# A change to a kernel

A Trainium2 kernel in raw Bass. Each change is traced through the code before it is run; then its result is given, and at the end why.

## The inputs

From the reference program:

~~~python
D_MODEL = 1024
BATCH = 1
SEQ = 1024
DEPTH = 1
DEC_BATCH = 8
DEC_SEQ = 1
PAST_LEN = 512
PAGE_SIZE = 128
N_HEADS = 8
HEAD_DIM = 64
D_ATTN = N_HEADS * 2 * HEAD_DIM
POOL_WINDOWS = (2, 4, 8, 16)
N_POOL_GROUPS = len(POOL_WINDOWS)
D_POOL = D_MODEL // 2
POOL_GROUP = D_POOL // N_POOL_GROUPS
POOL_BUF = max(POOL_WINDOWS) - 1
D_FF = 4 * D_MODEL
ROPE_THETA = 10000.0
Q_BLOCK = 128
RMS_EPS = 1e-6
SUBLN_EPS = 1e-5
NEG_INF = -1e30
OFF_Q = D_POOL
OFF_K = OFF_Q + D_ATTN
OFF_V = OFF_K + D_ATTN
OFF_G = OFF_V + D_ATTN
D_IN = OFF_G + 2 * D_MODEL
kernel_name = 'hybrid_pool_diffattn_decode_step'
_drawn_inputs = setup_inputs
def setup_inputs(seed: int = 0) -> dict:
    key = jax.random.key(seed)
    ks = jax.random.split(key, 24)
    f32 = jnp.float32
    def nrm(k, shape, scale):
        return jax.random.normal(k, shape, f32) * scale
    n_pages = PAST_LEN // PAGE_SIZE
    n_pool_pages = (DEC_BATCH * n_pages * 5) // 4
    page_table = jax.random.permutation(ks[5], n_pool_pages)[:DEC_BATCH * n_pages]
    page_table = page_table.reshape(DEC_BATCH, n_pages).astype(jnp.int32)
    return {
        'x_prompt': nrm(ks[0], (BATCH, SEQ, D_MODEL), 1.0),
        'x_sample': nrm(ks[1], (DEC_BATCH, DEC_SEQ, D_MODEL), 1.0),
        'state_pool': nrm(ks[2], (DEPTH, DEC_BATCH, POOL_BUF, D_POOL), 1.0),
        'cache_k': nrm(ks[3], (DEPTH, n_pool_pages, PAGE_SIZE, N_HEADS, 2 * HEAD_DIM), 1.0),
        'cache_v': nrm(ks[4], (DEPTH, n_pool_pages, PAGE_SIZE, N_HEADS, 2 * HEAD_DIM), 1.0),
        'page_table': page_table,
        'g_mix': 1.0 + nrm(ks[6], (DEPTH, D_MODEL), 0.05),
        'w_in': nrm(ks[7], (DEPTH, D_MODEL, D_IN), D_MODEL ** -0.5),
        'w_pool_grp': nrm(ks[8], (DEPTH, N_POOL_GROUPS, POOL_GROUP, POOL_GROUP), POOL_GROUP ** -0.5),
        'pool_scale': 1.0 + nrm(ks[9], (DEPTH, D_POOL), 0.1),
        'w_pool_proj': nrm(ks[10], (DEPTH, D_POOL, D_MODEL), D_POOL ** -0.5),
        'lambda_q1': nrm(ks[11], (DEPTH, HEAD_DIM), 0.1),
        'lambda_k1': nrm(ks[12], (DEPTH, HEAD_DIM), 0.1),
        'lambda_q2': nrm(ks[13], (DEPTH, HEAD_DIM), 0.1),
        'lambda_k2': nrm(ks[14], (DEPTH, HEAD_DIM), 0.1),
        'g_subln': 1.0 + nrm(ks[15], (DEPTH, 2 * HEAD_DIM), 0.05),
        'w_attn_proj': nrm(ks[16], (DEPTH, D_ATTN, D_MODEL), D_ATTN ** -0.5),
        'w_o': nrm(ks[17], (DEPTH, D_MODEL, D_MODEL), D_MODEL ** -0.5),
        'g_mlp': 1.0 + nrm(ks[18], (DEPTH, D_MODEL), 0.05),
        'w_up': nrm(ks[19], (DEPTH, D_MODEL, D_FF), D_MODEL ** -0.5),
        'w_down': nrm(ks[20], (DEPTH, D_FF, D_MODEL), D_FF ** -0.5),
        'g_final': 1.0 + nrm(ks[21], (D_MODEL,), 0.05),
    }
def setup_inputs(seed=0):
    import zlib
    import numpy as np
    out = dict(_drawn_inputs(seed))
    spreads = {}
    factors = {'lambda_k2': 3.796, 'g_subln': 2.8}
    for name, (base, spread) in spreads.items():
        noise = np.random.default_rng([zlib.crc32(name.encode()), seed]).standard_normal(out[name].shape)
        drawn = base * np.exp(spread * noise) if base else spread * noise
        out[name] = __import__('jax').numpy.asarray(drawn.astype(out[name].dtype))
    for name, factor in factors.items():
        out[name] = (out[name] * factor).astype(out[name].dtype)
    return out
~~~

## The kernel

This version passes the check below. Parts that the changes do not touch are left out, as marked.

~~~python
from contextlib import ExitStack
import concourse.bass as bass
from concourse import mybir
ALU = mybir.AluOpType
ACT = mybir.ActivationFunctionType
AX_X = mybir.AxisListType.X
F32 = mybir.dt.float32
F32R = mybir.dt.float32r
BF16 = mybir.dt.bfloat16
P = 128
D = 1024
KT = D // P
SEQ = 1024
DEC = 8
TOK = SEQ + DEC
NTT = SEQ // P
NCH = 3
CH = TOK // NCH
HEADS = 8
# ... lines 20 to 22 left out
FF = 4 * D
# ... lines 24 to 26 left out
BUF = 15
PAD = BUF + 1
PAGES = 4
PAST = PAGES * P
OFF_Q = D_POOL
OFF_K = OFF_Q + D
OFF_V = OFF_K + D
OFF_G = OFF_V + D
SCALE = HD ** -0.5
RMS_EPS = 1e-6
SUBLN_EPS = 1e-5
LAM_INIT = 0.8 - 0.6
ROUNDS = [0, 1, 2, 3, 4, 6, 8, 10, 12]
W_QKV = 4 * HEADS
RAW_QKV = 16 * HEADS
PART_A = [("u", 0), ("u", 1), ("gate", 6), ("grp", 0), ("u", 2), ("gate", 7), ("grp", 1), ("u", 3), ("grp", 2),
          ("gate", 0), ("grp", 3), ("pool", 0), ("gate", 1), ("pool", 1), ("gate", 2), ("pool", 2), ("gate", 3), ("pool", 3),
          ("gate", 4), ("pool", 4), ("gate", 5), ("pool", 5), ("pool", 6), ("pool", 7)] + [("ga", n) for n in range(KT)]
# ... lines 45 to 52 stand in the diff
KH = KT // 2
NH = TOK // 2
CW = NH // 2
W_BLOCKS = 7
GROUP = 2 * W_BLOCKS + KT
BLOCKS = FG * GROUP
WQ = 4
LOW_ROW = 4 * DEC
def need(eng, sem, value):
    if isinstance(value, int) and value <= 0:
        return
    eng.wait_ge(sem, value)
def decoder_layer(nc, ins, outs):
    (x_prompt, x_sample, state_pool, cache_k, cache_v, page_table, g_mix, w_in, w_pool_grp, pool_scale,
# ... lines 67 to 69 left out
    q_scr = nc.dram_tensor("q_sample_scratch", [DEC, D], F32, kind="Internal").ap()
    oT_scr = nc.dram_tensor("attention_out_scratch", [HEADS, P, SEQ], F32, kind="Internal").ap()
# ... lines 72 to 77 left out
    def put(name, shape, dtype, at=None):
        size = 1
        for n in shape[1:]:
            size *= n
        size *= 2 if dtype == BF16 else 4
        off = cursor[0] if at is None else at
        t = nc.alloc_sbuf_tensor_at(name, shape, dtype, offset=off)
        end = (off + size + 31) // 32 * 32
        if at is None:
            cursor[0] = end
        return t, end
    ident, _ = put("ident", [P, P], F32)
    identb, _ = put("identb", [P, P], BF16)
    mask, _ = put("mask", [P, P], BF16)
    stat, _ = put("stat", [P, 64], F32)
    cols, _ = put("cols", [P, 32], F32)
    nlam, _ = put("nlam", [P, 1], F32)
    half_neg, _ = put("half_neg", [P, 64], F32)
    ones, _ = put("ones", [P, P], F32)
    pages, _ = put("pages", [1, DEC * PAGES], mybir.dt.int32)
    base_h = cursor[0]
    h_hi, _ = put("h_hi", [P, KT, TOK], F32R)
    h_lo, _ = put("h_lo", [P, KT, TOK], F32R)
    w_raw, _ = put("w_raw", [P, 3, KT, P], F32)
    w_hi, _ = put("w_hi", [P, 3, KT, P], F32R)
    w_lo, _ = put("w_lo", [P, 3, KT, P], F32R)
    base = cursor[0]
    kv_st, _ = put("kv_st", [P, 2, NTT + 1, 2, P], F32)
    qs_st, _ = put("qs_st", [P, 2, P], F32)
    q_nat, _ = put("q_nat", [P, P], F32)
    qk_hi, _ = put("qk_hi", [P, 2, 2, SEQ], F32R)
    qk_lo, _ = put("qk_lo", [P, 2, 2, SEQ], F32R)
    v_hl, _ = put("v_hl", [P, 2, NTT, 2, P], F32R)
    rope_c, _ = put("rope_c", [P, NTT + 1, HD], F32)
    rope_s, _ = put("rope_s", [P, NTT + 1, HD], F32)
    rc, _ = put("rc", [P, 2 * P], F32)
    rs, _ = put("rs", [P, 2 * P], F32)
    sums, _ = put("sums", [P, NTT, 2], F32)
    rsum, _ = put("rsum", [P, NTT, 2], F32)
    mx, _ = put("mx", [P, 2, 2], F32)
    nbias, _ = put("nbias", [P, 2, 2], F32)
    ratio, _ = put("ratio", [P, 2], F32)
    ssq, _ = put("ssq", [P, 2, NTT], F32)
    o_var, _ = put("o_var", [P, NTT], F32)
    o_rstd, _ = put("o_rstd", [P, NTT], F32)
    junk, _ = put("junk", [P, P], F32)
    o_low, _ = put("o_low", [P, P], F32)
    over = cursor[0]
    prob, _ = put("prob", [P, 2, 2, SEQ], F32)
    aT_hi, _ = put("aT_hi", [P, SEQ], F32R)
    aT_lo, _ = put("aT_lo", [P, SEQ], F32R)
    o_st, _ = put("o_st", [P, 2, NTT, P], F32)
    oT_st, _ = put("oT_st", [P, SEQ], F32, (nc.sbuf_usable_end - 4 * SEQ) // 32 * 32)
    end_attn = cursor[0]
    x_in, a = put("x_in", [P, 3, D], F32, over)
    x_nrm, a = put("x_nrm", [P, 2, D], F32, a)
    g_bc, a = put("g_bc", [P, D], F32, a)
    x_junk, a = put("x_junk", [P, D], F32, a)
    lam_in, a = put("lam_in", [P, 4, HD], F32, a)
    lam_pr, a = put("lam_pr", [P, 2, HD], F32, a)
    mask_in, a = put("mask_in", [P, P], F32, a)
    assert a <= end_attn
# ... lines 140 to 151 stand in the diff
    pl_lo, a = put("pl_lo", [P, TOK], F32R, a)
    assert a <= r4 - 4 * D
    merged, _ = put("merged", [P, KT, TOK], F32, r3)
    gx, _ = put("gx", [P, KT, TOK], F32, r3)
    ff_lo, a = put("ff_lo", [P, KH, TOK], F32R, r3)
    ff_hi, _ = put("ff_hi", [P, KH, TOK], F32R, a)
    ff_raw, _ = put("ff_raw", [P, KH, TOK], F32, r3)
    y_hi, a = put("y_hi", [P, NG, TOK], F32R, r4)
    y_lo, a = put("y_lo", [P, NG, TOK], F32R, a)
    smp_q, _ = put("smp_q", [P, D], F32, tmp)
    smp_k, _ = put("smp_k", [P, D], F32, r4 - 4 * D)
    smp_v, _ = put("smp_v", [P, D], F32, r4 + 2 * NG * TOK * 4 - 4 * TOK)
    ga_sig, _ = put("ga_sig", [P, KT, TOK], F32, r4)
    o_hi = nc.alloc_sbuf_tensor_at("o_hi", [P, HEADS, TOK], F32R, offset=base_h + full)
    mg_hi = nc.alloc_sbuf_tensor_at("mg_hi", [P, KT, TOK], F32R, offset=base_h)
    mg_lo, _ = put("mg_lo", [P, KT, TOK], F32R, r4)
    q_bc = [put("q_bc0", [P, D], F32, slot2[1])[0], put("q_bc1", [P, D], F32, slot2[2])[0]]
# ... lines 169 to 175 left out
    h_smp, _ = put("h_samples", [P, KT, LOW_ROW + DEC], F32R, a)
# ... lines 177 to 181 left out
    sc_all, a = put("sc_all", [P, PAGES, P], F32, a)
    z_smp, _ = put("z_smp", [P, 3 * P], F32, a)
    sm_w, a = put("sm_w", [P, PAST], F32, a)
    a_all, a = put("a_all", [P, PAGES, DEC * HEADS], F32, a)
# ... lines 186 to 196 left out
    x_smp, _ = put("x_smp", [P, D], F32, slot2[0])
# ... lines 198 to 201 left out
    sq_sum, _ = put("sq_sum", [P, TOK], F32, tmp)
    diag, a = put("diag", [P, NTT + 1, P], F32, a)
    assert a <= nc.sbuf_usable_end
    r_bc, _ = put("r_bc", [P, TOK], F32, tmp)
# ... lines 206 to 215 left out
    late = [t + full // 2 for t in early]
    c_b11 = combo("b11", [base_h + full])
    c_t1 = combo("t1", [base_h + full + full // 2])
    c_t2 = combo("t2", [early[0], late[0]])
    c_b22 = combo("b22", [early[1], late[1]])
    c_t3 = combo("t3", [early[2], late[2]])
    c_b21 = combo("b21", [early[3], late[3]])
    w0 = base_h + 2 * full
# ... lines 224 to 240 left out
    gf_bc, a = put("gf_bc", [P, D], F32, gf_at)
    y_st, _ = put("y_st", [P, NTT, D], F32, base_h)
    y_sst, a = put("y_sst", [P, 2, D], F32, t0)
    y_junk, a = put("y_junk", [P, D], F32, a)
    assert a <= gf_at
    assert a <= nc.sbuf_usable_end
    with ExitStack() as ctx:
# ... lines 248 to 252 left out
        def sem(name):
            return ctx.enter_context(nc.semaphore(name))
# ... lines 255 to 267 left out
        s_s, s_mx, s_nb, s_exp = sem("scores_ready"), sem("max_ready"), sem("bias_ready"), sem("exp_ready")
        s_rsum, s_ratio, s_a = sem("rsum_ready"), sem("ratio_ready"), sem("weights_ready")
        s_at, s_athi, s_atlo = sem("wT_ready"), sem("wT_hi_ready"), sem("wT_lo_ready")
        s_o, s_ol, s_oe, s_oq = sem("o_ready"), sem("o_low_out"), sem("o_out"), sem("o_squares")
        s_ovar, s_orstd, s_on = sem("o_var"), sem("o_rstd"), sem("o_normed")
        s_ont, s_one, s_ot = sem("onT_ready"), sem("onT_out"), sem("oT_stored")
        s_kv = [sem(f"kv_stored{i}") for i in range(2)]
        s_ones, s_tile, s_free = sem("ones_ready"), sem("product_ready"), [sem(f"product_out{i}") for i in range(2)]
        s_in2, s_smp, s_state, s_gf = sem("pool_consts_in"), sem("samples_in"), sem("state_in"), sem("g_final_in")
        s_pg = [sem(f"pages_in{i}") for i in range(2)]
        s_xin = [sem(f"x_cols_in{i}") for i in range(2)]
        s_xs = sem("x_samples_in")
# ... lines 280 to 285 stand in the diff
        s_win, s_pooled, s_plhi, s_pllo, s_yhi = [sem(n) for n in ("window", "pooled", "pl_hi", "pl_lo", "y_hi")]
        s_tail, s_tailc, s_wghi, s_wglo = [sem(n) for n in ("tailT", "tail_out", "wg_hi", "wg_lo")]
        s_own, s_vt, s_vtc = sem("own_steps"), sem("vT_ready"), sem("vT_out")
        s_prod, s_kred, s_sct, s_soft, s_sexp = [sem(n) for n in ("k_products", "k_sums", "scoresT", "soft_steps",
                                                                  "sample_exp")]
        s_sela, s_vout, s_v, s_osq, s_oss, s_osv, s_osr, s_osmp = [sem(n) for n in (
            "sel_weights", "v_out", "v_ready", "os_steps", "os_sum", "os_var", "os_rstd", "os_ready")]
        s_hread = sem("h_low_read")
        s_ohi, s_olo, s_addm, s_mghi, s_mglo = [sem(n) for n in ("o_hi", "o_lo", "merged_added", "mg_hi", "mg_lo")]
        s_xt, s_xc, s_sqr, s_sqs = sem("xT_ready"), sem("xT_out"), sem("x1_squares"), sem("squares_added")
        s_n2, s_v2, s_r2 = [sem(n) for n in ("n2_sum", "n2_var", "n2_rstd")]
# ... lines 297 to 310 left out
        def n_rounds(i):
            return 1 if i < 4 else 2
        N_CONST = 16 * 10
        def first_h_bank(t, r):
            return ps[:, 2 + 2 * (t % 2) + r]
        def first_z(t):
            return ps[:, (0, 7)[t % 2]]
        def z_of(hp, t):
            if hp == 0:
                return first_z(t)
            return ps[:, 3] if t in (1, NTT) else bank_z
# ... lines 322 to 328 stand in the diff
            w = a_all[:, g:g + n, bass.ds(b * HEADS, HEADS)]
            return part, part, w.unsqueeze(3).to_broadcast([P, n, HEADS, P])
        SET = (3, 0)
        def psum_set(sp):
            return ps[:, SET[sp]:SET[sp] + NCH, 0:CH]
        def chunks(ap):
            return ap.rearrange("p (c n) -> p c n", c=NCH)
        def part_a():
            l = 0
            for s_, (kind, n) in enumerate(PART_A):
                yield s_, kind, n, (s_ // 2, s_ % 2, l // 2, l % 2)
                l += kind != "grp"
        def later(s_half, s_par):
            return s_half, s_par, s_half - NG // 2, s_par
        at = {(kind, n): t for s_, kind, n, t in part_a()}
        tile_at = [s_ for s_, kind, n, t in part_a() if kind != "grp"]
# ... lines 345 to 358 left out
        def quarters(slot):
            w = m_pair[slot]
            return w[:, 0:KH, 0:P], w[:, KH:KT, 0:P], w[:, 0:KH, P:2 * P], w[:, KH:KT, P:2 * P]
        def weight_source(k):
            g, i = divmod(k, GROUP)
            slot = raw_load(k) % 2
            if i >= 2 * W_BLOCKS:
                n = (i - 2 * W_BLOCKS) % KH
                return m_down[slot][:, :, n * P:(n + 1) * P]
            a11, a12, a21, a22 = quarters(slot)
# ... lines 369 to 387 left out
        def _(sp):
# ... lines 389 to 395 left out
            def load_qkv(h):
                need(sp, s_wlo, WQ * h)
                for j, off in enumerate((OFF_Q, OFF_K, OFF_V)):
                    sp.dma_start(w_raw[:, j], w_in0[:, :, bass.ds(h * P + off, P)]).then_inc(s_raw[j], 16)
            def store_kv(h, par):
# ... lines 401 to 407 left out
                sp.dma_start(q_scr[:, bass.ds(h * P, P)], qs_st[0:DEC, par]).then_inc(s_kv[par], 16)
            load_x(0)
            sp.dma_start(ident[:], c_ident).then_inc(s_ident, 16)
            sp.dma_start(g_bc[:], g_mix[0:1].to_broadcast([P, D])).then_inc(s_g, 16)
# ... lines 412 to 440 left out
            def load_mlp(n):
                g, i = divmod(n, 4)
                slot = n % 2
                if n >= 2:
                    last = up_block(g, i - 2, W_BLOCKS - 1) if i >= 2 else down_block(g - 1, KH * (i + 1) - 1)
                    sp.wait_ge(s_mlo, last + 1)
                if i < 2:
                    sp.dma_start(m_pair[slot][:], w_up0[:, :, bass.ds((2 * g + i) * 2 * P, 2 * P)]).then_inc(s_mraw[slot], 16)
                else:
                    sp.dma_start(m_down[slot][:], w_down0[:, bass.ds(g, 1), :, (i - 2) * KH * P:(i - 1) * KH * P].rearrange(
                        "p a k n -> p (a k) n")).then_inc(s_mraw[slot], 16)
            w_col = {"u": 0, "gate": OFF_G // P, "ga": OFF_G // P + KT}
            sources = [(w_pool, NG, n) if kind == "pool" else (w_in0, KT, n + w_col[kind])
                       for kind, n in PART_A if kind != "grp"]
            def load(lh, lp, src, kts, col):
# ... lines 456 to 470 stand in the diff
            sp.wait_ge(s_const, N_CONST)
            store_kv(HEADS - 2, 0)
            sp.wait_ge(s_wlo, W_QKV)
            load_a(0)
            load_a(1)
            sp.dma_start(wg_raw[:], w_pool_grp[0].rearrange("g c d -> c g d")).then_inc(s_in2, 16)
            sp.dma_start(inv_n[:], c_inv).then_inc(s_in2, 16)
            sp.dma_start(state[0:DEC * BUF], state_pool[0].rearrange("b r c -> (b r) c")).then_inc(s_state, 16)
            store_kv(HEADS - 1, 1)
            load_a(2)
            load_a(3)
            sp.dma_start(new_pool_s[0, :, 0:BUF - 1], state_pool[0, :, 1:BUF]).then_inc(s_out, 16)
            sp.wait_ge(s_one, 2 * HEADS)
            for s_ in s_kv:
                sp.wait_ge(s_, 80 * HEADS // 2)
            sp.dma_start(smp_q[0:DEC], q_scr).then_inc(s_smp, 16)
            sp.dma_start(smp_k[0:DEC], new_k_s[0, :, 0].rearrange("b h e -> b (h e)")).then_inc(s_smp, 16)
            sp.dma_start(smp_v[0:DEC], new_v_s[0, :, 0].rearrange("b h e -> b (h e)")).then_inc(s_smp, 16)
            load_keys(0)
            sp.wait_ge(s_ot, 16 * HEADS)
            sp.dma_start(sel[:], c_sel).then_inc(s_sel, 16)
            sp.dma_start(eye8[0:DEC], c_eye8).then_inc(s_sel, 16)
            load_keys(1)
            def store_tail():
# ... lines 495 to 508 stand in the diff
                sp.wait_ge(s_out, 48)
                sp.dma_start(x_smp[0:DEC], xs_).then_inc(s_xs, 16)
            before = -1
            for l in range(4, len(tile_at) + KT):
                freed = (tile_at + list(range(S_ATTN, S_OUT)))[l - 4]
# ... lines 514 to 531 stand in the diff
                    load(l // 2, l % 2, w_attn, KT, l - len(tile_at))
                before = freed
            for m in range(0, KT // 2):
                for par in range(2):
                    load((S_OUT - NG) // 2 + m, par, w_out, KT, 2 * m + par)
                    sp.wait_ge(s_xt, 2 * m + 1)
                    sp.dma_start(x_nat[par][:], xp[:, :, bass.ds((2 * m + par) * P, P)]).then_inc(s_xin[par], 16)
            last_out = out_tile(KT // 2 - 1, 1)
            sp.wait_ge(s_wlo, W_QKV + 2 * last_out[2] + last_out[3] + 1)
            load_mlp(0)
            tile_done(sp, last_out)
            for n in range(1, 4 * FG):
                load_mlp(n)
            sp.wait_ge(s_blk, up_block(FG - 1, 1, W_BLOCKS - 1) + 1)
            sp.dma_start(gf_bc[:], g_final.unsqueeze(0).to_broadcast([P, D])).then_inc(s_gf, 16)
# ... lines 547 to 555 left out
        def _(pe):
# ... lines 557 to 566 left out
            def project(hp, t, half):
                n = rows(t)
                bank = z_of(hp, t)
                if half == 0:
# ... lines 571 to 573 left out
                if hp and t == NTT:
                    if half == 0:
                        pe.wait_ge(s_hs, 2)
                    for kt in range(4 * half, 4 * half + 4):
# ... lines 578 to 585 left out
                    mm.then_inc(s_z if half == 1 else s_wq, 1)
                    return
                for kt in range(4 * half, 4 * half + 4):
# ... lines 589 to 593 left out
                if half == 1:
# ... lines 595 to 652 left out
            def product(t, a_hi, a_lo, kts, ready=None, r0=1, between=None, part=None, half_read=None,
                        read=None):
                sh, sp, lh, lp = t
                first, behind = part or (0, kts)
                if first == 0:
                    pe.wait_ge(s_wlo, W_QKV + 2 * lh + lp + 1)
                    need(pe, s_free[sp], sh)
                for kt in range(first, behind):
# ... lines 661 to 669 left out
            def passes(sp, wh, wl, ah, al, first, last):
                for m, (w, a) in enumerate(((wh, ah), (wh, al), (wl, ah))):
                    for c in range(NCH):
                        mm = pe.matmul(ps[:, SET[sp] + c, 0:CH], w, a[:, c * CH:(c + 1) * CH],
                                       start=(first and m == 0), stop=(last and m == 2))
# ... lines 675 to 741 left out
            u_tiles = [t for s_, kind, n, t in part_a() if kind == "u"]
            def first_product(first, behind):
                product(u_tiles[0], h_hi, h_lo, KT, part=(first, behind))
# ... lines 745 to 747 left out
            def last_head_out():
                out_transposes(last, 1, 0, (ps[:, 6], ps[:, 7]))
                out_transposes(last, 1, 1, (ps[:, 6], ps[:, 7]))
            def state_transposes():
# ... lines 752 to 767 left out
            def tail_transpose(g):
                tile_out(pe, at["u", g])
                n = BUF + DEC
                pe.transpose(bank_o[0:n, g * P:(g + 1) * P], up[:, PAD + TOK - n:PAD + TOK], ident[:]).then_inc(s_tail, 1)
            def score_transposes():
                pe.wait_ge(s_kred, DEC)
                pe.wait_ge(s_vtc, 1)
                for g in range(PAGES):
                    mm = pe.transpose(ps[:, 6, g * P:(g + 1) * P], sc_all[:, g], ident[:])
                mm.then_inc(s_sct, 1)
            def select_weights():
# ... lines 779 to 781 left out
                for g in range(PAGES):
                    pe.matmul(bank_o[:, g * 64:(g + 1) * 64], sm_w[:, g * P:(g + 1) * P], sel[:], start=True, stop=True)
                pe.matmul(bank_o[:, 256:320], ones_a[:], sel[:], start=True, stop=True).then_inc(s_sela, 1)
            def cached_values(b):
                pe.wait_ge(s_vout, 2)
                pe.wait_ge(s_vs, VS * (b + 1))
                for h in range(HEADS):
                    mm = pe.matmul(ps[:, 6, b * HEADS + h:b * HEADS + h + 1], kv_pg[:, b % 2, 0, h * P:(h + 1) * P],
                                   ones[:, 0:1], start=True, stop=True)
                mm.then_inc(s_v, 1)
            def last_rows_ready():
                tile_out(pe, at["grp", NG - 1])
            n_bh = DEC * HEADS
            def sample_norms():
                pe.wait_ge(s_osq, 3)
                pe.matmul(bank_o[0:n_bh, 0:1], o_s[:, 2], ones[:, 0:1], start=True, stop=True).then_inc(s_oss, 1)
            def spread_norms():
                pe.wait_ge(s_osd, 1)
                pe.matmul(bank_o[:, 64:64 + n_bh], ones[0:n_bh], o_s[0:n_bh, 3], start=True, stop=True).then_inc(s_oss, 1)
                pe.wait_ge(s_xs, 16)
                for k in range(KT):
                    mm = pe.transpose(ps[:, 6, k * DEC:(k + 1) * DEC], x_smp[0:DEC, k * P:(k + 1) * P],
                                      ident[0:DEC, 0:DEC])
# ... lines 805 to 814 stand in the diff
                    continue
                if kind in ("u", "gate", "ga"):
                    product(t, h_hi, h_lo, KT, between=beside.get((kind, n)),
                            read=s_hread if (kind, n) == ("ga", KT - 1) else None)
                    if kind == "u":
                        tail_transpose(n - 1)
                elif kind == "grp":
                    if n == NG - 1:
                        tail_transpose(n)
                    pe.wait_ge(s_pllo, n + 1)
                    pe.wait_ge(s_wglo, 1)
                    need(pe, s_free[t[1]], t[0])
                    passes(t[1], wg_hi[:, n], wg_lo[:, n], pl_hi, pl_lo, True, True)
                else:
                    if n == 0:
                        for g in range(NG - 1):
                            tile_out(pe, at["grp", g])
                    product(t, y_hi, y_lo, NG, between={NG - 2: last_rows_ready} if n == 0 else None)
                if s_ == OWN_AT:
                    own_transposes()
                if s_ == SCORES_AT:
# ... lines 836 to 842 stand in the diff
            for m in range(0, KT // 2):
                for par in range(2):
                    pe.wait_ge(s_xin[par], 16 * m + 16)
                    pe.wait_ge(s_xc, 2 * m + par + 1)
                    for k in range(NTT):
                        mm = pe.transpose(ps[:, 6 + k // 4, k % 4 * P:(k % 4 + 1) * P], x_nat[par][:, k], ident[:])
                    mm.then_inc(s_xt, 1)
                    product(out_tile(m, par), mg_hi, mg_lo, KT, s_mglo, half_read=s_mgf if 2 * m + par == KT - 1 else None)
            def token_sums():
                pe.wait_ge(s_sqs, KT + 1)
                pe.wait_ge(s_xc, KT + 1)
# ... lines 854 to 880 left out
            def up_pair(g, p):
                q, k = 2 * g + p, up_block(g, p, 0)
                first = q == 0
                a = acc_a(p)
                if first:
# ... lines 886 to 892 left out
                half_product(k, a, c_b11, True, (8, 8) if first else ())
                if first:
# ... lines 895 to 901 left out
                half_product(k + 2, a, c_t2, False, (9, 14) if first else (), {1: token_sums} if first else None)
                pe.wait_ge(s_part, 3 * q + 2)
                half_product(k + 3, acc_b, c_b22, False, (10, 13) if first else ())
                pe.wait_ge(s_part, 3 * q + 3)
                half_product(k + 4, a, c_t3, False, (11, 15) if first else (), {3: spread_factors} if first else None)
                if first:
# ... lines 908 to 912 left out
                half_product(k + 5, acc_c, c_b21, True, (12, 16) if first else (), {1: spread_sample_factors} if first else None)
                pe.wait_ge(s_ev, 3 * q + 2)
                half_product(k + 6, a, c_t4, False, (17, 18) if first else ())
# ... lines 916 to 947 left out
        def _(act):
# ... lines 949 to 1000 left out
            def on_out(h, r, banks=bank_t[::-1]):
# ... lines 1002 to 1006 left out
                if r == 1:
                    act.wait_ge(s_one, 2 * h + 2)
                    act.dma_start(oT_scr[bass.ds(h, 1)].rearrange("a e n -> e (a n)"), oT_st[:]).then_inc(s_ot, 16)
# ... lines 1010 to 1072 left out
                tile_done(act, t)
                act.activation(chunks(gate) if place is None else place, psum_set(t[1]), ACT.Sigmoid).then_inc(s_free[t[1]], 1)
            high(0)
            high(1)
            head(HEADS - 1, 1, False, True)
            o_out(HEADS - 1, 1, NTT - 1)
            o_squares(HEADS - 1, 1, NTT - 1)
            on_out(HEADS - 1, 0, (ps[:, 6], ps[:, 7]))
            on_out(HEADS - 1, 1, (ps[:, 6], ps[:, 7]))
            act.wait_ge(s_one, 2 * HEADS)
            act.wait_ge(s_pad, 1)
            def pooled_high(g):
# ... lines 1085 to 1091 stand in the diff
                        done = act.activation(part, part, ACT.Copy, scale=a_all[:, g, b * HEADS + h:b * HEADS + h + 1])
                done.then_inc(s_vp, 1)
            def attention_high():
                act.wait_ge(s_osmp, 1)
                act.wait_ge(s_xt, 1)
                act.activation(xsT.rearrange("p k b -> p (k b)"), ps[:, 6, 0:64], ACT.Copy).then_inc(s_xc, 1)
                for h in range(HEADS):
                    act.wait_ge(s_oraw[h // 2], 16)
                    if h < KT - 1:
                        act.wait_ge(s_hread, h + 1)
                    else:
                        tile_done(act, at["ga", KT - 1])
                    act.activation(o_hi[:, h], o_raw[:, h], ACT.Copy).then_inc(s_ohi, 1)
            last_pool = None
            for s_, kind, n, t in part_a():
                if kind == "u":
# ... lines 1108 to 1111 left out
                    act.activation(chunks(up[:, PAD:PAD + TOK]), psum_set(t[1]), ACT.Copy).then_inc(s_free[t[1]], 1)
# ... lines 1113 to 1118 left out
                elif kind == "grp":
                    tile_done(act, t)
                    act.activation(chunks(y_hi[:, n]), psum_set(t[1]), ACT.Copy, scale=scale_c[:, n:n + 1]).then_inc(s_yhi, 1)
                    if n < NG - 1:
                        pooled_high(n + 1)
                    else:
                        act.wait_ge(s_tail, NG)
                        act.activation(tail_st[0:BUF + DEC], bank_o[0:BUF + DEC, 0:D_POOL], ACT.Copy).then_inc(s_tailc, 1)
                elif kind == "gate":
                    if n == KT - 1:
                        act.wait_ge(s_own, 1)
                    elif last_pool is not None:
                        tile_out(act, last_pool)
# ... lines 1132 to 1157 stand in the diff
                    act.activation(dst[:, 8:9], ps[:, 6, 64:65], ACT.Copy).then_inc(s_vtc, 1)
                if s_ == SCORES_AT:
                    act.wait_ge(s_soft, 3)
                    act.activation(sm_w[:], ps[:, 6], ACT.Exp, bias=dst[:, 2:3], scale=SCALE, accum_out=dst[:, 3:4])
                    act.activation(dst[:, 4:5], dst[:, 8:9], ACT.Exp, bias=dst[:, 2:3], scale=SCALE).then_inc(s_sexp, 1)
                if s_ == SELECT_AT:
                    act.wait_ge(s_sela, 1)
                    act.activation(a_all.rearrange("p g m -> p (g m)"), bank_o[:, 0:256], ACT.Copy).then_inc(s_vout, 1)
                    act.activation(a_new[:], bank_o[:, 256:320], ACT.Copy).then_inc(s_vout, 1)
                    act.wait_ge(s_vout, 1)
                    weigh_half(0)
            def block_high(k):
# ... lines 1170 to 1187 left out
            for n in range(KT):
# ... lines 1189 to 1191 left out
                act.activation(xT[:, par, 0:SEQ].rearrange("p (b n) -> p b n", b=2), ps[:, 6:8], ACT.Copy)
                act.activation(xT[:, par, SEQ:TOK], xsT[:, n], ACT.Copy).then_inc(s_xc, 1)
# ... lines 1194 to 1222 left out
            def copy_factors():
                act.wait_ge(s_n2, 2)
                act.activation(r_bc[:, 0:SEQ].rearrange("p (b n) -> p b n", b=2), ps[:, 0:2], ACT.Copy).then_inc(s_rbc, 1)
                act.wait_ge(s_n2, 3)
                act.activation(r_bc[:, SEQ:TOK], ps[:, 0, 0:DEC], ACT.Copy).then_inc(s_rbc, 1)
# ... lines 1228 to 1235 left out
            def squares(q, c):
                kt, half = ff_place(q, c)
                act.wait_ge(s_scl, 4 * q + c + 1)
                x = ff_raw[:, kt, half]
                act.activation(ff_hi[:, kt, half], x, ACT.Square)
# ... lines 1241 to 1297 left out
        def _(dve):
# ... lines 1299 to 1304 left out
            def x_variance(t):
                n = rows(t)
                dve.wait_ge(s_sq, t + 1)
                dve.tensor_scalar(stat[0:n, 16 + t:17 + t], stat[0:n, t:t + 1], 1.0 / D, RMS_EPS, ALU.mult,
# ... lines 1309 to 1426 left out
            for t in range(NTT + 5):
# ... lines 1428 to 1437 left out
                if t == NTT + 3:
                    dve.wait_ge(s_hlo, 2 * (NTT + 1))
                    h_rows = h_smp.rearrange("p k (j b) -> p k j b", b=DEC)
                    dve.tensor_copy(h_smp[:, :, 0:DEC], h_hi[:, :, SEQ:TOK]).then_inc(s_hs, 1)
                    dve.tensor_copy(h_rows[:, :, 1:], h_lo[:, :, SEQ:TOK].unsqueeze(2).to_broadcast(
# ... lines 1443 to 1467 left out
            def pooling(g):
                w = WINDOWS[g]
                done = sum(range(1, g + 1))
                src, reach = up, 1
                if g:
                    dve.wait_ge(s_pllo, g)
                for k in range(g + 1):
# ... lines 1475 to 1478 left out
                    dve.tensor_tensor(dst_[:, lo_:PAD + SEQ], src[:, lo_:PAD + SEQ], src[:, lo_ - reach:PAD + SEQ - reach],
                                      ALU.add).then_inc(s_win, 1)
                    src, reach = dst_, 2 * reach
                dve.tensor_copy(us[:, g, :, BUF], up[:, PAD + SEQ:PAD + TOK]).then_inc(s_ufx, 1)
                dve.wait_ge(s_win, done + g + 1)
                dve.tensor_tensor(ufix[:, 0:w - 1], src[:, PAD:PAD + w - 1], inv_n[:, 0:w - 1], ALU.mult)
                dve.scalar_tensor_tensor(pooled[:, w - 1:SEQ], src[:, PAD + w - 1:PAD + SEQ], 1.0 / w,
                                         up[:, PAD + w - 1:PAD + SEQ], ALU.mult, ALU.subtract)
# ... lines 1487 to 1491 left out
                dve.scalar_tensor_tensor(pooled[:, SEQ:TOK], ufix[:, 16:16 + DEC], 1.0 / w, us[:, g, :, BUF], ALU.mult,
                                         ALU.subtract)
                dve.tensor_tensor(pooled[:, 0:w - 1], ufix[:, 0:w - 1], up[:, PAD:PAD + w - 1],
# ... lines 1495 to 1508 left out
            def sum_keys(b):
                dve.wait_ge(s_pg[b % 2], 80 * (b // 2) + 80)
                dve.tensor_tensor(kv_pg[:, b % 2], kv_pg[:, b % 2], q_bc[b % 2][:].unsqueeze(1).to_broadcast([P, PAGES, D]),
                                  ALU.mult).then_inc(s_prod, 1)
                dve.wait_ge(s_prod, b + 1)
                dve.tensor_reduce(sc_all[:, :, b * 16:(b + 1) * 16],
                                  kv_pg[:, b % 2].rearrange("p g (m e) -> p g m e", e=HD), AX_X,
# ... lines 1516 to 1525 left out
                dve.tensor_tensor(dst[:, 5:6], dst[:, 3:4], dst[:, 4:5], ALU.add).then_inc(s_soft, 1)
                dve.wait_ge(s_soft, 4)
                dve.reciprocal(dst[:, 6:7], dst[:, 5:6])
                dve.scalar_tensor_tensor(dst[:, 7:8], cols[:, 15:16], nlam[:], cols[:, 14:15], ALU.mult,
                                         ALU.add).then_inc(s_soft, 1)
                dve.wait_ge(s_soft, 5)
                dve.tensor_tensor(dst[:, 9:10], dst[:, 7:8], dst[:, 6:7], ALU.mult).then_inc(s_soft, 1)
                dve.wait_ge(s_soft, 6)
                dve.tensor_scalar(sm_w[:], sm_w[:], dst[:, 9:10], None, ALU.mult).then_inc(s_soft, 1)
                dve.tensor_tensor(dst[:, 10:11], dst[:, 4:5], dst[:, 9:10], ALU.mult).then_inc(s_soft, 1)
                dve.wait_ge(s_soft, 8)
                dve.tensor_scalar(ones_a[:], ones[:], dst[:, 10:11], None, ALU.mult).then_inc(s_soft, 1)
# ... lines 1538 to 1544 stand in the diff
                dve.wait_ge(s_vp, b + 1)
                dve.wait_ge(s_vw, b + 1)
                dve.tensor_tensor(kv_pg[:, slot, 0:2], kv_pg[:, slot, 0:2], kv_pg[:, slot, 2:4], ALU.add).then_inc(s_vs, 1)
                dve.wait_ge(s_vs, VS * b + 1)
                dve.tensor_tensor(kv_pg[:, slot, 0], kv_pg[:, slot, 0], kv_pg[:, slot, 1], ALU.add).then_inc(s_vs, 1)
            def sample_outputs():
                dve.wait_ge(s_vout, 2)
                dve.wait_ge(s_v, DEC)
                v_bh = vT.rearrange("p (h b) -> p b h", h=HEADS)
                dve.tensor_tensor(o_s[:, 1].rearrange("p (b h) -> p b h", b=DEC), v_bh,
                                  a_new.rearrange("p (b h) -> p b h", b=DEC), ALU.mult).then_inc(s_osq, 1)
                dve.wait_ge(s_osq, 1)
# ... lines 1557 to 1569 stand in the diff
                                         ALU.mult).then_inc(s_osmp, 1)
            def attention_low():
                for h in range(HEADS):
                    dve.wait_ge(s_ohi, h + 1)
                    dve.tensor_tensor(o_lo[:, h], o_raw[:, h], o_hi[:, h].bitcast(F32), ALU.subtract).then_inc(s_olo, 1)
            dve.wait_ge(s_ust, 1)
            dve.tensor_copy(us[:, :, :, 0:BUF], ps[:, 6, 0:NG * DEC * BUF].rearrange("p (g b r) -> p g b r", g=NG, b=DEC)
                            ).then_inc(s_us, 1)
            dve.wait_ge(s_in2, 32)
            for s_, kind, n, t in part_a():
                if kind == "u":
                    tile_out(dve, t)
# ... lines 1582 to 1585 left out
                        own_scores()
                    if n == 0:
                        dve.wait_ge(s_wghi, 1)
                        dve.tensor_tensor(wg_lo[:], wg_raw[:], wg_hi[:].bitcast(F32), ALU.subtract).then_inc(s_wglo, 1)
                        pooled_low(0)
                        next_low(t)
                elif kind == "grp":
                    tile_done(dve, t)
                    dve.wait_ge(s_yhi, n + 1)
                    dve.scalar_tensor_tensor(chunks(y_lo[:, n]), psum_set(t[1]), scale_c[:, n:n + 1],
                                             chunks(y_hi[:, n].bitcast(F32)), ALU.mult,
                                             ALU.subtract).then_inc(s_free[t[1]], 1)
# ... lines 1598 to 1624 stand in the diff
                    next_low(t)
                else:
                    tile_done(dve, t)
                    tile_out(dve, at["gate", n])
                    dve.tensor_tensor(chunks(merged[:, n]), psum_set(t[1]), gate_place(n), ALU.mult).then_inc(s_free[t[1]], 1)
                    next_low(t)
                    if n == N_EARLY - 1:
                        weigh_values(0)
                        weigh_values(1)
                    elif n == KT - 2:
# ... lines 1635 to 1641 stand in the diff
                if s_ == SCORES_AT:
                    sample_softmax()
            def attention_tile(n):
                t = ap_tile(n)
                tile_done(dve, t)
                tile_out(dve, at["ga", n])
                dve.tensor_tensor(chunks(ga_sig[:, n]), psum_set(t[1]), chunks(ga_sig[:, n]), ALU.mult).then_inc(s_free[t[1]], 1)
                tile_out(dve, t)
                dve.tensor_tensor(merged[:, n], merged[:, n], ga_sig[:, n], ALU.add).then_inc(s_addm, 1)
                next_low(t)
            def merged_low(n):
                dve.wait_ge(s_mghi, n + 1)
# ... lines 1654 to 1685 left out
            def t4_sum(half):
                j = 2 * half
# ... lines 1688 to 1733 left out
            def token_variances():
                dve.wait_ge(s_n2, 1)
                dve.tensor_scalar(stat[:, 16:16 + NTT], ps[:, 0, 0:NTT], 1.0 / D, RMS_EPS, ALU.mult, ALU.add)
                dve.tensor_scalar(stat[0:DEC, 24:25], ps[0:DEC, 0, NTT:NTT + 1], 1.0 / D, RMS_EPS, ALU.mult,
# ... lines 1738 to 1744 left out
            def raw_sum(q, c):
                kt, half = ff_place(q, c)
# ... lines 1747 to 1749 left out
                dve.tensor_tensor(two(ff_raw[:, kt, half]), acc, two(part), ALU.add).then_inc(s_ev, 1)
            def scaled(q, c):
                kt, half = ff_place(q, c)
                if q == 0 and c == 0:
                    dve.wait_ge(s_rbc, 2)
                x = two(ff_raw[:, kt, half])
# ... lines 1756 to 1761 left out
                dve.scalar_tensor_tensor(x, source, 0.0, two(r_bc[:, half]), ALU.max, ALU.mult).then_inc(s_scl, 1)
            def ff_low(q, c):
                kt, half = ff_place(q, c)
                dve.wait_ge(s_fsq, 4 * q + c + 1)
                dve.tensor_tensor(ff_lo[:, kt, half], ff_raw[:, kt, half], ff_hi[:, kt, half].bitcast(F32),
# ... lines 1767 to 1846 left out
            for t in range(NTT + 2):
                if t <= NTT:
                    n = rows(t)
                    dve.wait_ge(s_ysq, t + 1)
                    dve.tensor_scalar(stat[0:n, 16 + t:17 + t], stat[0:n, t:t + 1], 1.0 / D, RMS_EPS, ALU.mult,
# ... lines 1852 to 1862 left out
        def _(pool):
# ... lines 1864 to 1906 left out
            pool.memset(up[:, 0:PAD], 0.0).then_inc(s_pad, 1)
            pool.wait_ge(s_osv, 1)
            n_bh = DEC * HEADS
            pool.tensor_tensor(dst[0:n_bh, 17:18], dst[0:n_bh, 16:17], half_neg[0:n_bh, 0:1], ALU.pow).then_inc(s_osr, 1)
# ... lines 1911 to 1918 left out
def constants():
# ... lines 1920 to 1922 left out
    pos[SEQ:] = PAST
# ... lines 1924 to 1941 left out
OUTS = [(1, SEQ, D), (DEC, 1, D), (1, 1, SEQ, HEADS, DH), (1, 1, SEQ, HEADS, DH), (1, 1, BUF, D_POOL),
        (1, DEC, 1, HEADS, DH), (1, DEC, 1, HEADS, DH), (1, DEC, BUF, D_POOL)]
INS = ["x_prompt", "x_sample", "state_pool", "cache_k", "cache_v", "page_table", "g_mix", "w_in", "w_pool_grp",
       "pool_scale", "w_pool_proj", "lambda_q1", "lambda_k1", "lambda_q2", "lambda_k2", "g_subln", "w_attn_proj",
       "w_o", "g_mlp", "w_up", "w_down", "g_final"]
def kernel(**inputs):
# ... lines 1948 to 1952 left out
    arrays.update(constants())
    arrays = {f"in_{name}": a for name, a in arrays.items()}
    ins = [nc.dram_tensor(name, a.shape, mybir.dt.from_np(a.dtype), kind="ExternalInput").ap()
           for name, a in arrays.items()]
    outs = [nc.dram_tensor(f"out_{i}", shape, F32, kind="ExternalOutput").ap() for i, shape in enumerate(OUTS)]
# ... lines 1958 to 1960 left out
~~~

## The check

Each version is built for the chip and then run in the instruction-level simulator with its race detector on. The run must end, and the outputs must be finite and agree with the reference within bounds. A version can fail by a data race, a semaphore race, a deadlock, NaN or inf, wrong values, a read of memory that it has not written, or a refusal by the build. The simulator fills memory that was never written with NaN and refuses most reads of bytes that still belong to an earlier tile. The race detector takes semaphore waits and drains, with what follows from them, as order. Queue order serves between TensorE's matmuls and transposes, except in the row-tile case below; on another engine it does not order a compute instruction's write after an earlier compute instruction's read, whatever the distance. It also counts as data races, when nothing orders them, two engines on one PSUM bank and 32-partition quadrant, reads included; two matmuls from different row tiles of one tiling mode into one bank and quadrant; and two Pool instructions in which different Q7 cores both read or both write the same 16 partitions, the cores being counted from each operand's start partition. A wait on an engine's compute instruction covers its earlier compute instructions. Most reads of SBUF or PSUM bytes last written under another tensor's name are refused, padding included.

## Change 1, to the kernel above

~~~diff
--- before.py
+++ after.py
@@ -45,8 +45,9 @@
 N_EARLY = 6
 OWN_AT, SCORES_AT, SELECT_AT, TAIL_AT = 5, 20, 21, 10
 REDUCE_AT = (2, 6, 10, 12, 13, 15, 16, 18)
-VALUES_AT = (23, 24, 25, 26, 27, 27, 28, 29)
-V_LOAD_AT = REDUCE_AT[6:] + (23, 23, 24, 25, 26, 27)
+V_LATE_AT = REDUCE_AT[6:] + (22, 23, 23, 24, 25, 26)
+V_FRONT_AT = REDUCE_AT[6:] + (22, 23, 24, 25, 26, 27)
+O_LOAD_AT = (28, 29)
 S_ATTN = len(PART_A)
 S_OUT = S_ATTN + KT
 FG = 8
@@ -140,12 +141,13 @@
     full = KT * TOK * 4
     r2, r3, r4, tmp = base, base + full, base + 2 * full, base + 3 * full
     slot2 = [t for t in (base - 3 * 3 * KT * P * 4 + i * 3 * KT * P * 4 + 2 * KT * P * 4 for i in range(3))]
-    kv_pg, _ = put("kv_pages", [P, 2, PAGES, D], F32, r2)
+    kv_slots, _ = put("kv_pages", [P, 2, HEADS // 2 * TOK], F32, r2)
+    kv_pg = kv_slots[:, :, 0:PAGES * D].rearrange("p s (g d) -> p s g d", g=PAGES)
     o_raw, _ = put("o_raw", [P, HEADS, TOK], F32, r2)
     o_lo, _ = put("o_lo", [P, HEADS, TOK], F32R, r2)
     x1, _ = put("x1", [P, KT, TOK], F32, r2)
     x1_chunks = x1.rearrange("p k (c n) -> p k c n", c=NCH)
-    up, a = put("up", [P, PAD + TOK], F32, r2 + 8 * PAGES * D)
+    up, a = put("up", [P, PAD + TOK], F32, r2 + full)
     win, a = put("win", [P, 2, PAD + SEQ], F32, a)
     pooled, a = put("pooled", [P, TOK], F32, a)
     pl_hi, a = put("pl_hi", [P, TOK], F32R, a)
@@ -280,6 +282,7 @@
         s_oraw = [sem(f"o_in{i}") for i in range(HEADS // 2)]
         s_pad, s_ust, s_us = sem("pad_ready"), sem("stateT_ready"), sem("stateT_out")
         s_osd, s_diag, s_rbc = sem("os_diag"), sem("diag_ready"), sem("r_bc_ready")
+        s_vfront, s_vlate = [[sem(f"v_pages_{half}_in{i}") for i in range(2)] for half in ("front", "late")]
         s_vw, s_vs, s_vp = sem("v_weighed"), sem("v_sums"), sem("v_products")
         s_sel = sem("selectors_in")
         s_ufx = sem("sample_window")
@@ -322,7 +325,6 @@
         def z_before(hp, t):
             before = {0: 0, 1: 0, 2: 1, NTT: 2}.get(t, t)
             return 9 * hp + before
-        PG_K = 16 * (PAGES + 1) * DEC // 2
         VS = 2
         def weighing(b, slot, g, n=PAGES // 2):
             part = kv_pg[:, slot, g:g + n].rearrange("p g (h e) -> p g h e", h=HEADS)
@@ -456,15 +458,15 @@
                 if not (isinstance(lh, int) and lh == 0):
                     sp.wait_ge(s_wlo, W_QKV + 2 * lh + lp - 1)
                 sp.dma_start(w_raw[:, lp, 0:kts], src[:, :, bass.ds(col * P, P)]).then_inc(s_raw[lp], 16)
-            def load_pages(b, slot, cache):
-                for g in range(PAGES):
+            def load_pages(b, slot, cache, first, behind, landed):
+                for g in range(first, behind):
                     page = sp.value_load(pages[0:1, bass.ds(b * PAGES + g, 1)], min_val=0,
                                          max_val=cache_k.shape[1] - 1)
                     sp.dma_start(kv_pg[:, slot, g],
-                                 cache[0, bass.ds(page, 1)].rearrange("a s h e -> s (a h e)")).then_inc(s_pg[slot], 16)
+                                 cache[0, bass.ds(page, 1)].rearrange("a s h e -> s (a h e)")).then_inc(landed[slot], 16)
             def load_keys(b):
                 need(sp, s_kred, b - 1)
-                load_pages(b, b % 2, cache_k)
+                load_pages(b, b % 2, cache_k, 0, PAGES, s_pg)
                 sp.dma_start(q_bc[b % 2][:], q_scr[b:b + 1].to_broadcast([P, D])).then_inc(s_pg[b % 2], 16)
             def load_a(l):
                 load(l // 2, l % 2, *sources[l])
@@ -495,14 +497,18 @@
                 sp.wait_ge(s_tailc, 1)
                 sp.dma_start(new_pool_p[0, 0], tail_st[0:BUF]).then_inc(s_out, 16)
                 sp.dma_start(new_pool_s[0, :, BUF - 1], tail_st[BUF:BUF + DEC]).then_inc(s_out, 16)
-            def load_values(b):
+            def load_late_values(b):
                 if b < 2:
                     sp.wait_ge(s_kred, DEC - 1 + b)
                 else:
+                    sp.wait_ge(s_vs, VS * (b - 2) + 1)
+                load_pages(b, b % 2, cache_v, PAGES // 2, PAGES, s_vlate)
+            def load_front_values(b):
+                if b >= 2:
                     sp.wait_ge(s_v, b - 1)
-                load_pages(b, b % 2, cache_v)
+                load_pages(b, b % 2, cache_v, 0, PAGES // 2, s_vfront)
             def load_attention(j):
-                sp.wait_ge(s_v, DEC - 1 if j == 0 else DEC)
+                sp.wait_ge(s_v, DEC - 1 if j < 2 else DEC)
                 sp.dma_start(o_raw[:, 2 * j:2 * j + 2, 0:SEQ],
                              oT_scr[2 * j:2 * j + 2].rearrange("h e n -> e h n")).then_inc(s_oraw[j], 16)
             def load_samples():
@@ -514,18 +520,23 @@
                 for b in range(2, DEC):
                     if before <= REDUCE_AT[b - 2] < freed:
                         load_keys(b)
+                if before <= V_LATE_AT[0] < freed:
+                    load_late_values(0)
                 for b in range(DEC):
-                    if before <= V_LOAD_AT[b] < freed:
-                        load_values(b)
+                    if before <= V_FRONT_AT[b] < freed:
+                        load_front_values(b)
+                    if b + 1 < DEC and before <= V_LATE_AT[b + 1] < freed:
+                        load_late_values(b + 1)
                 if before <= TAIL_AT < freed:
                     store_tail()
                 if before <= SELECT_AT < freed:
                     load_samples()
-                if before <= VALUES_AT[6] < freed:
+                if before <= O_LOAD_AT[0] < freed:
                     load_attention(0)
-                if before <= VALUES_AT[7] < freed:
-                    for j in range(1, HEADS // 2):
-                        load_attention(j)
+                    load_attention(1)
+                if before <= O_LOAD_AT[1] < freed:
+                    load_attention(2)
+                    load_attention(3)
                 if l < len(tile_at):
                     load_a(l)
                 else:
@@ -805,10 +816,9 @@
                 mm.then_inc(s_xt, 1)
             def values_of(b):
                 return lambda: cached_values(b)
-            beside = {("u", 1): {1: last_head_out, 3: state_transposes}, ("ga", 0): {5: values_of(1)},
-                      ("ga", 1): {5: values_of(2)}, ("ga", 2): {1: values_of(3)}, ("ga", 3): {1: values_of(4), 7: values_of(5)},
-                      ("ga", 4): {5: values_of(6)}, ("ga", 5): {5: values_of(7)},
-                      ("ga", 6): {0: sample_norms, 3: spread_norms}}
+            beside = {("u", 1): {1: last_head_out, 3: state_transposes}, ("ga", 0): {3: values_of(1)},
+                      ("ga", 6): {3: values_of(7), 6: sample_norms}, ("ga", 7): {1: spread_norms}}
+            beside.update({("ga", b - 1): {3: values_of(b)} for b in range(2, DEC - 1)})
             pe.wait_ge(s_atlo, 12 * HEADS)
             for s_, kind, n, t in part_a():
                 if s_ == 0:
@@ -836,7 +846,7 @@
                     score_transposes()
                 if s_ == SELECT_AT:
                     select_weights()
-                if s_ == VALUES_AT[0]:
+                if (kind, n) == ("pool", KT - 1):
                     cached_values(0)
             for n in range(KT):
                 product(ap_tile(n), o_hi, o_lo, KT, s_olo)
@@ -1085,7 +1095,7 @@
                 act.wait_ge(s_pooled, g + 1)
                 act.activation(pl_hi[:], pooled[:], ACT.Copy).then_inc(s_plhi, 1)
             def weigh_half(b):
-                act.wait_ge(s_pg[b % 2], PG_K + 16 * PAGES * (b // 2 + 1))
+                act.wait_ge(s_vlate[b % 2], 8 * PAGES * (b // 2 + 1))
                 for g in range(PAGES // 2, PAGES):
                     for h in range(HEADS):
                         part = kv_pg[:, b % 2, g, h * P:(h + 1) * P]
@@ -1132,26 +1142,17 @@
                     sigmoid(t, gate_place(n))
                     next_high(t)
                 elif kind == "ga":
-                    if n == KT - 1:
+                    if n < KT - 2:
+                        weigh_half(n + 2)
+                    elif n == KT - 1:
                         attention_high()
                     sigmoid(t, chunks(ga_sig[:, n]))
                     next_high(t)
-                    if n == 0:
-                        weigh_half(3)
-                    elif n == 1:
-                        weigh_half(4)
-                        weigh_half(5)
-                    elif n == 2:
-                        weigh_half(6)
-                    elif n == 3:
-                        weigh_half(7)
                 else:
                     last_pool = t
                     next_high(t)
                     if n == KT - 2:
                         weigh_half(1)
-                    elif n == KT - 1:
-                        weigh_half(2)
                 if s_ == OWN_AT:
                     act.wait_ge(s_vt, 1)
                     act.activation(vT[:], ps[:, 6, 0:64], ACT.Copy)
@@ -1538,7 +1539,7 @@
             def weigh_values(b):
                 if b == 0:
                     dve.wait_ge(s_vout, 1)
-                dve.wait_ge(s_pg[b % 2], PG_K + 16 * PAGES * (b // 2 + 1))
+                dve.wait_ge(s_vfront[b % 2], 8 * PAGES * (b // 2 + 1))
                 dve.tensor_tensor(*weighing(b, b % 2, 0), ALU.mult).then_inc(s_vw, 1)
             def sum_values(b):
                 slot = b % 2
@@ -1557,13 +1558,15 @@
                 dve.tensor_tensor(o_s[:, 0], ps[:, 6, 0:64], o_s[:, 1], ALU.add).then_inc(s_osq, 1)
                 dve.wait_ge(s_osq, 2)
                 dve.tensor_tensor(o_s[:, 2], o_s[:, 0], o_s[:, 0], ALU.mult).then_inc(s_osq, 1)
-            def sample_rows():
+            def sample_scales():
                 dve.wait_ge(s_oss, 1)
                 n_bh = DEC * HEADS
                 dve.tensor_scalar(dst[0:n_bh, 16:17], bank_o[0:n_bh, 0:1], 1.0 / DH, SUBLN_EPS, ALU.mult,
                                   ALU.add).then_inc(s_osv, 1)
                 dve.wait_ge(s_osr, 1)
                 dve.tensor_scalar(o_s[0:n_bh, 3], ident[0:n_bh, 0:n_bh], dst[0:n_bh, 17:18], None, ALU.mult).then_inc(s_osd, 1)
+            def sample_rows():
+                n_bh = DEC * HEADS
                 dve.wait_ge(s_oss, 2)
                 dve.scalar_tensor_tensor(o_raw[:, :, SEQ:TOK], o_s[:, 0].rearrange("p (b h) -> p h b", b=DEC), cols[:, 1:2],
                                          bank_o[:, 64:64 + n_bh].rearrange("p (b h) -> p h b", b=DEC), ALU.mult,
@@ -1598,27 +1601,14 @@
                     if n < NG - 1:
                         pooled_low(n + 1)
                 elif kind == "ga":
-                    if n == 0:
-                        weigh_values(3)
-                        sum_values(2)
-                    elif n == 1:
-                        sum_values(3)
-                        weigh_values(4)
-                    elif n == 2:
-                        weigh_values(5)
-                        sum_values(4)
-                    elif n == 3:
-                        sum_values(5)
-                        weigh_values(6)
-                    elif n == 4:
-                        weigh_values(7)
-                        sum_values(6)
-                        sum_values(7)
-                    elif n == KT - 3:
+                    if n < KT - 2:
+                        weigh_values(n + 2)
+                        sum_values(n + 2)
+                    elif n == KT - 2:
                         sample_outputs()
-                    elif n == KT - 2:
+                        sample_scales()
+                    else:
                         sample_rows()
-                    elif n == KT - 1:
                         attention_low()
                     next_low(t)
                 elif kind == "gate":
@@ -1635,7 +1625,6 @@
                         sum_values(0)
                     elif n == KT - 1:
                         sum_values(1)
-                        weigh_values(2)
                 for b in range(DEC):
                     if REDUCE_AT[b] == s_:
                         sum_keys(b)
~~~

### Trace

1. The diff in order.
 - Schedule constants: `V_LATE_AT` = (16,18,22,23,23,24,25,26), `V_FRONT_AT` = (16,18,22,23,24,25,26,27), `O_LOAD_AT` = (28,29).
 - Layout: `kv_slots` is [P,2,4128] F32 and `kv_pg` is a view on it; `up` moves to `r2 + full`.
 - Semaphores: `s_vfront[2]` and `s_vlate[2]` are new; `PG_K` goes.
 - SP: values load as late (pages 2,3) and front (pages 0,1) halves; `load_attention(1)` waits for `s_v` 7.
 - PE: `beside` is rearranged, bank 6 and `bank_o`.
 - ACT: `weigh_half` waits on `s_vlate` and, for batches 2 to 7, moves to the front of ga 0 to 5.
 - DVE: `weigh_values` waits on `s_vfront`; `sample_scales` is split from `sample_rows`; the ga schedule changes.

2. Layout. `full` = 8·1032·4 = 33024. Slot 0 holds bytes 0..16384 of a 16512-byte slot; slot 1 holds 16512..32896. From `r3`, `up` 4192, `win` 8320, `pooled`, `pl_hi`, `pl_lo` 4128 each sum to 24896. The assert allows 33024−4096 = 28928. All sizes are multiples of 32, so it holds.

3. Do the moved buffers cover a new older tensor? From `base`: `kv_st` ends at 18432, `qs_st` 19456, `q_nat` 19968, `qk_hi` 36352, `qk_lo` 52736, `v_hl` 69120. `up` was 32768..36960 and is 33024..37216: both in `qk_hi` parity 1 and `qk_lo` parity 0. `pl_lo` now ends at 57920, inside `v_hl` parity 0 as before. Slot 1 of `kv_pg` still covers the same four tensors, and its loads keep the `s_kv`, `s_one` and `s_ot` waits. Nothing new is covered.

4. `merged` starts at `r3`, now the same byte as `up`. `merged[:, 0]` is written at pool 0, step 11, after `tile_done`. The last reader of `up` on PE is `tail_transpose(3)` at step 10, earlier in the PE queue. `merged[5]` (20640..24768) meets `pl_lo` (20768..24896) long after grp 3. DVE's own reads feed those tiles through semaphores. Closed.

5. View legality. The slice 0:4096 splits into g=4, d=1024, step one element inside a partition. `kv_pg[:, slot, g]`, the `(h e)` and `(m e)` splits keep contiguous inner runs. Partitions stay in dim 0. The 32 pad floats per slot are read by nobody.

6. Counts. Each half load raises its semaphore by 2·16 = 32; waits are `8 * PAGES * (b // 2 + 1)` = 32, 64, 96, 128. `s_pg` now carries only keys, 80 per load, and `sum_keys` waits for 80·(b//2)+80. Could increments of b and b+2 mix? `load_front_values(2)` waits for `s_v` 1, which follows `weigh_values(0)` past its wait. `load_late_values(2)` waits for `s_vs` 1, behind `s_vp` 1, behind ACT's wait on `s_vlate`. No mixing, which satisfies the Trainium skill's DMA page on one semaphore per in-flight slot.

7. Overwrites. Late pages 2,3 of b-2 are written by ACT and read by the first sum, whose increment is `VS*(b-2)+1`: 1 for b=2, 11 for b=7. Front pages 0,1 are read by the second sum and then by matmuls of `cached_values(b-2)`; `s_v` b-1 covers both through PE's wait on `s_vs`. `load_front_values(0)` and `(1)` have no wait of their own. For b=0 the separate `load_late_values(0)` line precedes it and waits for `s_kred` 7 (keys 6, slot 0). For b=1, in the pass with before=18, the loop index 0 issues late(1) with `s_kred` 8, then index 1 issues front(1). SP program order holds the front issues back.

8. Trips of SP against the others. PART_A has 32 steps, so `freed` is 0,1,2,4,5,7,9,11,... up to 31, then 32..35; weight load l follows low(l−2).
 - freed 23: late(2) needs `s_vs` 1 (DVE step 22); front(2) needs `s_v` 1, from PE after pool 7, whose weights l=19 are in. Then load 23.
 - freed 24: late(3) needs 3 (step 23), front(3) needs `s_v` 2, late(4) needs 5 (DVE step 24).
 PE issues `cached_values(1)` inside ga 0; it needs `s_vs` 4, from pool 7. DVE at ga 0 uses front(2) and ACT late(2), both already issued. No cycle.

9. Middle trip. freed 26: front(5) needs `s_v` 4, from ga 2, which needs `s_vs` 8 from DVE step 25; late(6) needs 9 from step 26. DVE step 27 then weighs 5; ACT's late(5) came at freed 25. PE at ga 3 needs weights l=23. Load 23 is issued at freed 23, and step 25 comes later. Does ACT's delayed sigmoid hold PE? ga 2 needs the set freed by the ga 0 sigmoid, behind `weigh_half(2)`, which needs only late(2). Closed.

10. Last trips. freed 28: front(7) needs `s_v` 6, from ga 4. DVE at ga 5 weighs and sums 7. PE at ga 6, kt 3, runs `cached_values(7)` with `s_vs` 16. The update loop gives ga 1..5 batches 2..6, so each batch appears once and in order, matching `s_v` counts.

11. Sample tail. At ga 6 DVE runs `sample_outputs` (`s_v` 8), raising `s_osq` to 3. PE at kt 6 issues `sample_norms`, giving `s_oss` 1. DVE `sample_scales` raises `s_osv`, Pool gives `s_osr`, DVE gives `s_osd`. At ga 7 PE spreads; DVE `sample_rows` takes `s_oss` 2; ACT `attention_high` takes `s_osmp` and `s_xt`. No engine waits for a later item of its own queue. Banks: PE's transposes into bank 6 follow `s_osd`, hence DVE's read of bank 6. DVE's read of `bank_o` column 0 is over before `s_osv`. ACT's copy from bank 6 waits for `s_osmp`, so `s_xc` also covers the `bank_o` read.

12. `load_attention(1)` now waits only for `s_v` 7. Rows 2,3 of `o_raw` are bytes 8256..16512, the DMA ending at 16480. Slot 1 starts at 16512, so only slot 0 is hit, last used by batch 6. With the old packing row 3 would have touched slot 1; the padding closes that. Rows 4..7 wait for `s_v` 8. `sample_rows` writes the SEQ:TOK columns of all rows after `s_v` 8, under the `o_raw` name, and `attention_high` waits for both.

13. Do the ACT and DVE weight conversions starve? Load 29 sits behind `s_v` 7 at freed 29, needed at ga 7; `s_v` 7 comes from ga 5. `load_attention(2)` and `(3)` sit at freed 30 behind `s_v` 8 from ga 6, before ACT's copies at ga 7. The semaphore total cannot be formed from the printed lines; four more is small growth.

14. Weighing: no fault was found. The riskiest new access is the earlier DMA into `o_raw` rows 2,3 while slot 1 is live, closed by `put("kv_pages", [P, 2, HEADS // 2 * TOK], ...)` with the `s_v` 7 wait. Next is the waitless front load, closed by the preceding late load on SP. A pass is forecast.

Verdict before the run: it passes the check (chance of passing: 88 in 100).

### Result

The version failed with a data race.

~~~text
RaceCondition: Single-core race (core 0)
WRITE(merged_104) without proper synchronization with prior op READ(pl_lo_103) which is PE instruction #3731, but this WRITE is only synchronized with PE instructions through #3725.
Prior Instruction I-5993 :  PE Matmult out=[dt.float32@ps_set+1024:[[4096, 128], [1, 344]]] in=[dt.float32r@pl_lo_103_set+688:[[1032, 128], [1, 344]], dt.float32r@wg_hi_121_set:[[512, 128], [1, 128]]] start_tensor_calc=False stop_tensor_calc=False tile_size=(128, 128) tile_position=(0, 0) 
Current Instruction I-16159 : ACT Activation wait:S[product_ready]>=3 out=[dt.float32@merged_104_set+6192:[[8256, 128], [1, 1032]]] in=[dt.float32@ps_set+1536:[[4096, 128], [512, 3], [1, 344]], 0, 1, 0] func=ActivationFunctionType.Sigmoid  update:S[product_out0]++1
~~~

## Trying a fix

The write is ACT's Sigmoid into `merged`, element 6192 = 6·1032, hence row 6, after `product_ready` 3: tile `("gate", 6)` at step 2. The prior read is a `grp` matmul on the last 344 columns of `pl_lo`; 3731 and 3725 count PE instructions. Row 6 starts at byte 6·4128 = 24768 from `r3`. Moving `up` from `r2 + 32768` to `r2 + full` adds 256 bytes, so `pl_lo` ends at 24896 instead of 24640 and shares 128 bytes with row 6. That early gate must survive all four groups, so a wait cannot cure it; the bytes must be disjoint. Slot 1's data ends at 16512 + 16384 = 32896, 128 bytes before `r2 + full`. Starting `up` there uses only padding and keeps the new slots.

~~~diff
--- before.py
+++ after.py
@@ -148,5 +148,5 @@
     x1, _ = put("x1", [P, KT, TOK], F32, r2)
     x1_chunks = x1.rearrange("p k (c n) -> p k c n", c=NCH)
-    up, a = put("up", [P, PAD + TOK], F32, r2 + full)
+    up, a = put("up", [P, PAD + TOK], F32, r2 + full // 2 + 4 * PAGES * D)
     win, a = put("win", [P, 2, PAD + SEQ], F32, a)
     pooled, a = put("pooled", [P, TOK], F32, a)
~~~

`pl_lo` then ends at byte 24768 from `r3`, exactly where row 6 of `merged` starts, and `up` starts exactly where slot 1's data ends. The first 128 bytes of `up` lie under the end of `o_raw` row 7, whose load still waits for `s_v` 8, as in the passing kernel. No count changes. The remaining risk is a fault in the new value schedule that this race hid; the traced waits make that less likely. Chance of passing: 85 in 100.

The patched version passed the check.

The run confirms that disjoint bytes remove the race and that the new value schedule passes with it; the patched version was not run on a chip. The patch cures the fault, adds no order and keeps the change's slots and value schedule; only the new start of `up` moves back, by 128 bytes. It gives up the slack: `up` meets slot 1's data and `pl_lo` meets the gate row with no byte between. `assert a <= r4 - 4 * D` could be tightened, since it would still admit the old overlap.

## Why change 1 failed

By the stated check, a write needs order after another engine's earlier read. Before the change these lines needed none: `pl_lo` stopped 128 bytes short of the gate row.

A chip would be harmed. By the code, `pooled_low(1)` to `pooled_low(3)` follow the sigmoid and overwrite 32 gate values per partition that `("pool", 6)` reads later (not run; the body of `pooled_low` is left out and is taken to write all of `pl_lo`). The Trainium skill's architecture overview calls unsynchronised concurrent access a real hazard.

The trace in hindsight. Step 4 went wrong. It noticed that `merged` and `up` now start at the same byte, then tested `merged[:, 0]` and "`merged[5]` (20640..24768) meets `pl_lo` (20768..24896) long after grp 3". Its own figures show `pl_lo` running past 24768, into a row that it did not visit. It reasoned as if the rows of `merged` were first written by the pool products in order.

The printed code pointed elsewhere. `PART_A` puts gates 6 and 7 at steps 2 and 5, `N_EARLY` is 6, and the pool product reads `gate_place(n)` much later, so those gates need a lasting home. The `s_own` wait before gate 7 fits row 7 lying over `smp_k` at `r4 - 4 * D`; gate 6 has no such wait, which fits row 6 having been free.

Step 2 accepted the assert against `r4 - 4 * D`, 28928 bytes from `r3`, which guards `smp_k` and not row 6. Step 3's "Nothing new is covered" looked at older tensors, not at later tenants already live.

To carry over. When a buffer chain is shifted over a shared region, compare its new byte range with every row of the overlapping tensor, and find the earliest writer of each row that shares bytes, including rows used early as parking space. A builder assert against one neighbour does not cover the others.
